# A change to a kernel

A Trainium2 kernel in raw Bass. Each change is traced through the code before it is run; then its result is given, and at the end why.

## The inputs

From the reference program:

~~~python
D_MODEL = 1024
BATCH = 1
SEQ = 256
DEPTH = 1
N_MIXERS = 2
RMS_EPS = 1e-6
GN_EPS = 1e-6
NEG_INF = -1e30
NSA_HEADS = 16
NSA_HEAD_DIM = 64
NSA_KV_GROUPS = 4
NSA_Q_PER_GROUP = NSA_HEADS // NSA_KV_GROUPS
NSA_WIDTH = NSA_HEADS * NSA_HEAD_DIM
NSA_KV_WIDTH = NSA_KV_GROUPS * NSA_HEAD_DIM
CMP_BLOCK = 32
CMP_STRIDE = 16
CMP_HIDDEN = 256
SLC_BLOCK = 64
SLC_TOPN = 16
SLC_Q_BLOCK = 32
WIN_SIZE = 512
WIN_Q_BLOCK = 128
FORCED_SCORE = 1e3
NSA_PROJ = NSA_WIDTH + 6 * NSA_KV_WIDTH + 3 * NSA_HEADS + 3 * NSA_WIDTH
REL_BUCKETS = 32
REL_MAX_DIST = 128
RET_HEADS = 4
RET_QK_DIM = 256
RET_V_DIM = 512
RET_QK_WIDTH = RET_HEADS * RET_QK_DIM
RET_WIDTH = RET_HEADS * RET_V_DIM
RET_CHUNK = 128
ROPE_BASE = 10000.0
RET_PROJ = 2 * RET_QK_WIDTH + 2 * RET_WIDTH
DEPTH_2 = 2
D_MIX = D_MODEL
SB_WIDTH = D_MIX // 2
CONV_WIDTH = D_MIX - SB_WIDTH
SB_HEAD_DIM = 64
SB_HEADS = SB_WIDTH // SB_HEAD_DIM
CONV_K = 3
Q_BLOCK = 128
D_FF = 7 * D_MODEL // 2
N_EXPERTS = 8
TOP_K = 2
def setup_inputs(seed=0):
    out = dict(first_inputs(seed))
    for name, value in second_inputs(seed + 1).items():
        if name != "x":
            out[name + "_2"] = value
    return out
def setup_inputs(seed=0):
    import zlib
    import numpy as np
    out = dict(_drawn_inputs(seed))
    spreads = {}
    factors = {'q_norm_g_2': 5.585,
     'k_norm_g_2': 4.736,
     'conv_b_2': 3.216,
     'attn_out_g_2': 2.892,
     'ple_norm_g_2': 81.075,
     'conv_out_g_2': 3.533,
     'ffn_norm_g_2': 4.069}
    for name, (base, spread) in spreads.items():
        noise = np.random.default_rng([zlib.crc32(name.encode()), seed]).standard_normal(out[name].shape)
        drawn = base * np.exp(spread * noise) if base else spread * noise
        out[name] = __import__('jax').numpy.asarray(drawn.astype(out[name].dtype))
    for name, factor in factors.items():
        out[name] = (out[name] * factor).astype(out[name].dtype)
    return out
~~~

## The kernel

This version passes the check below. Parts that the changes do not touch are left out, as marked.

~~~python
from contextlib import ExitStack
import numpy as np
import concourse.bass as bass
from concourse import mybir
F32 = mybir.dt.float32
F32R = mybir.dt.float32r
I32 = mybir.dt.int32
U32 = mybir.dt.uint32
ALU = mybir.AluOpType
ACT = mybir.ActivationFunctionType
AX = mybir.AxisListType.X
P = 128
S = 256
NT = S // P
D = 1024
KD = D // P
NB = 512
KU = 4
NH, DH, NG = 16, 64, 4
# ... lines 20 to 29 left out
FF = 3584
NFB = FF // NB
NE = 8
EPS = 1e-6
RAW = 6
SPL = 3
AHEAD = SPL - 1
UNITS_ROUND = 2 * NFB * 2 + FF // (KU * P) * 2
# ... lines 38 to 49 left out
def weight_units():
    def block(m, c0, n=NB, kt=KD):
        return [(m, k, min(KU, kt - k), c0, n) for k in range(0, kt, KU)]
# ... lines 53 to 65 left out
    for b in range(6):
        nsa += block("nsa_w_in", Z0 + b * NB)
    nsa += block("nsa_w_out", 0) + block("nsa_w_out", NB)
    def mix(i):
        out = []
        for b in range(6):
# ... lines 72 to 79 stand in the diff
    at, out = 0, {}
    for name, n in (("kv_c", 2), ("q", 4), ("kv_s", 2), ("kv_w", 2), ("gate", 1), ("cmp", 4), ("z", 12),
                    ("nsa_out", 4), ("in0", 12), ("o0", 4), ("ffn0", UNITS_ROUND), ("ple0", 6), ("in1", 12),
                    ("o1", 4), ("ffn1", UNITS_ROUND)):
        out[name] = at
        at += n
    out["ple1"] = out["ffn1"]
    return out
def build(nc, t, out):
    U = first_unit_of()
    B = {}
# ... lines 91 to 94 left out
        B[name] = nblk
        nblk += n
    z_blocks = range(B["z"], B["z"] + 6)
    B["ple1"] = B["ffn1"]
    block_end = {}
    for name, n, units in (("kv_c", 1, 2), ("q", 2, 2), ("kv_s", 1, 2), ("kv_w", 1, 2), ("gate", 1, 1),
                           ("cmp", 2, 2), ("z", 6, 2), ("nsa_out", 2, 2), ("in0", 6, 2), ("o0", 4, 1),
                           ("ffn0", BLOCKS_ROUND, 2), ("in1", 6, 2), ("o1", 4, 1), ("ffn1", BLOCKS_ROUND, 2)):
# ... lines 103 to 108 stand in the diff
    assert len(before) == U["ffn1"] and len(per_round) == UNITS_ROUND
    with ExitStack() as ctx:
        def sb(name, shape, dt=F32, scope=ctx):
            return scope.enter_context(nc.sbuf_tensor(name, shape, dt))
        def fill(name, used, scope=ctx):
# ... lines 114 to 118 left out
        whi = sb("whi", [P, SPL, KU * NB], F32R)
# ... lines 120 to 122 left out
        xh = sb("xh", [P, KD, S], F32R)
        xl = sb("xl", [P, KD, S], F32R)
# ... lines 125 to 141 left out
        with ExitStack() as nsa:
# ... lines 143 to 157 left out
            gate = sb("gate", [P, NT, 3 * NH], scope=nsa)
# ... lines 159 to 201 left out
        with ExitStack() as ff:
            gt = sb("gt", [P, NT, NB], scope=ff)
            ht = sb("ht", [P, NT, NB], scope=ff)
            pt_in = sb("pt_in", [P, 2, S], scope=ff)
            with ExitStack() as a:
                hTh = sb("hTh", [P, FF // P, S], F32R, scope=a)
                hTl = sb("hTl", [P, FF // P, S], F32R, scope=a)
                zeros = sb("zeros", [P, D], scope=a)
# ... lines 210 to 216 stand in the diff
                xin = sb("xin", [P, D], scope=a)
                pick = sb("pick", [P, NT, P], scope=a)
                lg = sb("lg", [P, NT, NE], scope=a)
# ... lines 220 to 226 left out
                ends = sb("ends", [P, 2, NT], scope=a)
                rowi = sb("rowi", [P, 2, NT], U32, scope=a)
                rowy = sb("rowy", [P, 2, NT], U32, scope=a)
# ... lines 230 to 243 stand in the diff
        y_dram = [nc.dram_tensor(f"y_scratch{half}", [2 * NE + 1, P, NB], F32, kind="Internal").ap() for half in range(2)]
        per = {}
        def sem(name, each_round=0):
            per[name] = each_round
            return ctx.enter_context(nc.semaphore(name))
        unit_loaded = [sem(f"unit_loaded{s}", 16 * UNITS_ROUND // RAW) for s in range(RAW)]
        high_done, low_done, half_used = (sem(n, 2 * UNITS_ROUND) for n in ("high_done", "low_done", "half_used"))
        banks_free = [sem(f"banks_free{i}", BLOCKS_ROUND // 2) for i in range(2)]
# ... lines 252 to 259 left out
        rows_ready = sem("rows_ready")
        dispatched = sem("dispatched")
        rows_stored = [sem(f"rows_stored{half}", 16) for half in range(2)]
# ... lines 263 to 269 stand in the diff
        gather_low = sem("gather_low", 2)
        rounds_known = sem("rounds_known")
        h_half = sem("h_half")
        stored = sem("stored")
# ... lines 274 to 332 left out
        ph_done = sem("ph_done")
# ... lines 334 to 363 left out
        p_loaded = sem("p_loaded")
        pl_done = sem("pl_done")
        class Prog:
            def __init__(self):
                self.r, self.n, self.split, self.post = None, 0, 0, False
            def at(self, semaphore, n):
# ... lines 370 to 376 stand in the diff
                return self.at(banks_free[b % 2], count)
        def pair(b):
            return 2 * (b % 2)
# ... lines 380 to 394 left out
        def factor(T):
            return st[:, 8 + T:9 + T]
        def unit_columns(v, post):
            if (v >= U["ffn1"]) != post:
                return KU * NB if v >= U["o1"] else before[v][2] * before[v][4]
            _, _, nk, _, n = after[v - U["ffn1"]] if post else before[v]
# ... lines 401 to 405 left out
        def _(sp):
            g = Prog()
            sp.dma_start(part("first"), t["small"][:, 0:FIRST]).then_inc(first_gain_loaded, 16)
            for half in range(2):
                c = slice(half * KU, (half + 1) * KU)
                sp.dma_start(xt[:, c], t["xt"][:, c]).then_inc(xt_loaded[half], 16)
            def load(u, unit, e=None):
                n = unit[2] * unit[4]
                s = u % RAW
                if u >= RAW:
                    sp.wait_ge(low_done, g.at(low_done, 2 * (u - RAW + 1)))
                src = t["w_moe"][bass.ds(e, 1), u - U["ffn1"], :, 0:n].rearrange("a p n -> p (a n)") \
                    if e is not None else t["w_fixed"][u if not g.post else u - U["ple1"] + len(before), :, 0:n]
                sp.dma_start(raw[:, s, 0:n], src).then_inc(unit_loaded[s], 16)
            for u, unit in enumerate(before):
                load(u, unit)
# ... lines 422 to 428 stand in the diff
                g.r = r
                for j, unit in enumerate(per_round):
                    load(U["ffn1"] + j, unit, e)
                    if j == NFB:
                        for half in range(2):
                            store(half, r, rows_stored[half])
                    if j == 2 * NFB:
                        sp.wait_ge(dispatched, 64)
                        sp.wait_ge(gathered, g.at(gathered, 2))
                        sp.dma_start(xin[:], tokens_dram[bass.ds(r + 1, 1)].rearrange("a p d -> p (a d)"))\
                            .then_inc(xin_loaded, 16)
            with sp.Fori(0, NE) as r:
                round_loads(r, r)
            g.r = None
            sp.wait_ge(rounds_known, 1)
            rounds = sp.value_load(nround[0:1, 0:1], min_val=NE, max_val=2 * NE)
            with sp.If(rounds > NE):
# ... lines 446 to 462 stand in the diff
                pool.dma_start(dst, src).then_inc(semaphore, 16)
            small(oh_loaded, oh[:], t["c_onehot"])
# ... lines 465 to 469 left out
            pool.dma_start(bias_dram, revb[:].unsqueeze(1).broadcast_to([NH, P, LREV])).then_inc(rev_stored, 16)
# ... lines 471 to 476 left out
            for i in range(2):
                pool.wait_ge(mixl_done, 2 * i + 2)
                small(p_loaded, pt_in[:], t["pt"][i])
                if i == 0:
                    pool.wait_ge(hidden_high, 1)
                    pool.memset(zeros[:], 0.0).then_inc(zeros_set, 1)
                    pool.wait_ge(zeros_set, 1)
                    pool.dma_start(tokens_dram.rearrange("a p d -> p a d"),
                                   zeros[:].unsqueeze(1).broadcast_to([P, 2 * NE + 1, D])).then_inc(rows_cleared, 16)
                    for half in range(2):
                        pool.dma_start(y_dram[half][NE + 1:2 * NE + 1].rearrange("a p n -> p a n"),
                                       zeros[:, 0:NB].unsqueeze(1).broadcast_to([P, NE, NB]))\
                            .then_inc(rows_cleared, 16)
            pool.wait_ge(router_logits, 1)
            pool.memset(yo[:], 0.0).then_inc(y_copied, 2)
            pool.wait_ge(rows_cleared, 48)
            pool.wait_ge(rows_ready, 1)
            for T in range(NT):
                for k in range(2):
# ... lines 496 to 509 stand in the diff
            def step(ins):
                g.n += 1
                ins.then_inc(act_step, 1)
                act.wait_ge(act_step, g.n)
            AC = nc.scalar.activation
            def split_to(u):
                while g.split <= u:
                    v = g.split
                    n = unit_columns(v, g.post)
                    act.wait_ge(unit_loaded[v % RAW], g.at(unit_loaded[v % RAW], 16 * (v // RAW + 1)))
                    for half in range(2):
                        if v >= SPL:
                            last = half if unit_columns(v - SPL, g.post) == n else 1
                            act.wait_ge(half_used, g.at(half_used, 2 * (v - SPL) + last + 1))
                        c = slice(half * n // 2, (half + 1) * n // 2)
                        AC(whi[:, v % SPL, c], raw[:, v % RAW, c], ACT.Copy).then_inc(high_done, 1)
                    g.split += 1
            def root(k):
                unused = sg[:].rearrange("p a r n -> p (a r n)").rearrange("p (t d) -> p t d", t=NT) if k == 0 else tok
                for i in range(NT):
                    ins = AC(unused[:, i, :], h[:, i, :], ACT.Square, accum_out=st[:, i:i + 1])
                step(ins)
                AC(st[:, 2:4], st[:, 0:2], ACT.Sqrt, scale=1.0 / D, bias=epst[:, 0:1])\
                    .then_inc(root_done, 1)
            def turned_high(k, half):
                act.wait_ge(h_turned, 2 * k + half - 1)
                for j in range(half * KU, (half + 1) * KU):
                    ins = AC(xh[:, j, :], turned_place(k, j), ACT.Copy, scale=gains[:, k, j:j + 1])
                ins.then_inc(xh_done, 1)
# ... lines 539 to 544 stand in the diff
                    c = slice(half * NB, (half + 1) * NB)
                    for T in range(NT):
                        if half and T == 0:
                            act.wait_ge(h_row, 1)
                        else:
                            act.wait_ge(banks_free[b % 2], g.freed(b))
# ... lines 551 to 568 left out
            def start(k, u):
                split_to(u)
                turned_high(k, 0)
                split_to(u + 1)
                turned_high(k, 1)
                root(k)
# ... lines 575 to 578 left out
            def evac(b, dst, src=None, func=ACT.Copy):
                act.wait_ge(half_used, g.through(b))
                AC(dst, both(b) if src is None else src, func).then_inc(banks_free[b % 2], 1)
            def evac_scaled(b, k, dst, n=NB, func=ACT.Copy):
                act.wait_ge(half_used, g.through(b))
                act.wait_ge(factor_done, k + 1)
                for T in range(NT):
                    ins = AC(dst[:, T], ps[:, pair(b) + T, 0:n], func, scale=factor(T))
                ins.then_inc(banks_free[b % 2], 1)
# ... lines 588 to 599 left out
            AC(revb[:], ps[0:NH, 4, 0:LREV], ACT.Copy).then_inc(rev_ready, 1)
# ... lines 601 to 604 left out
            for T in range(NT):
                for s in range(2):
                    ins = AC(kc2[:, T, :, s, :], ps[:, pair(b) + T, :].rearrange("p (g d) -> p g d", d=DH), ACT.Copy,
                             scale=factor(T))
# ... lines 609 to 613 left out
            AC(xwh[:], xw[:], ACT.Copy).then_inc(window_high, 1)
            for i in range(2):
# ... lines 616 to 624 left out
                if i == 0:
                    act.wait_ge(q_turned, 1)
                    AC(flat(qT[:]), flat(ps[:, 4:8, :]), ACT.Copy).then_inc(qT_done, 1)
# ... lines 628 to 631 left out
            AC(kT[:].rearrange("p a g n -> p (a g n)"), flat(ps[:, 4:8, :]), ACT.Copy).then_inc(kT_done, 1)
# ... lines 633 to 638 left out
            AC(lc[:], lc[:], ACT.Exp, scale=SC).then_inc(cmp_exp, 1)
# ... lines 640 to 687 left out
            def dense():
                ub, bb = U["ffn0"], B["ffn0"]
                for f in range(NFB):
                    split_to(ub + 4 * f + 1 + AHEAD)
                    if f == 0:
                        act.wait_ge(factor_spread, 2)
                        AC(dense_cols, ps[:, 4, 0:S], ACT.Copy).then_inc(factor_copied, 1)
                    b = bb + 2 * f
                    act.wait_ge(banks_free[b % 2], g.freed(b))
# ... lines 697 to 699 left out
                    AC(flat(hTh[:, f * KU:(f + 1) * KU, :]), flat(ht[:]), ACT.Copy).then_inc(hidden_high, 1)
                split_to(ub + UNITS_ROUND - 1)
            def expert(last_extra):
                ub, bb, fb = U["ffn1"], B["ffn1"], NFB
                def turn(f):
                    act.wait_ge(hidden_turned, g.at(hidden_turned, f + 1))
                    AC(mTh[:, f * KU:(f + 1) * KU, :], ps[:, 6 + f % 2, :].rearrange("p (k n) -> p k n", k=KU),
                       ACT.Copy).then_inc(hidden_high, 1)
                for f in range(NFB):
# ... lines 709 to 711 left out
                    act.wait_ge(banks_free[(b - 1) % 2], g.freed(b - 1))
                    AC(gt[:, 0, :], ps[:, pair(b), :], ACT.Silu).then_inc(banks_free[b % 2], 1)
# ... lines 714 to 721 left out
            def mix(i):
                start(3 * i + 1, U[f"in{i}"])
                ib, iu = B[f"in{i}"], U[f"in{i}"]
                for j in range(2):
                    split_to(iu + 2 * j + 1 + AHEAD)
                    evac_scaled(ib + j, 3 * i + 1, qk[:, j])
                    if j == 0:
                        act.wait_ge(factor_spread, 2 * i + 1)
                        AC(factor_cols, ps[:, 4, 0:S], ACT.Copy).then_inc(factor_copied, 1)
# ... lines 731 to 760 left out
                act.wait_ge(banks_free[(ib + 5) % 2], g.freed(ib + 5))
# ... lines 762 to 767 left out
                AC(st[:, 26:28], st[:, 24:26], ACT.Sqrt, scale=1.0 / NB, bias=epst[:, 0:1]).then_inc(mix_root, 1)
# ... lines 769 to 777 left out
                for j in range(2):
                    ins = AC(xh[:, mix_tile(2 + j), :].rearrange("p (t n) -> p t n", t=NT), pv_place(j), ACT.Copy,
                             scale=ogain[:, i, 2 + j:3 + j])
                ins.then_inc(mixh_done, 1)
                for j in range(2):
                    ins = AC(mixs[:, 2 + j, :].rearrange("p (t n) -> p t n", t=NT), pv_place(j), ACT.Square)
# ... lines 784 to 805 stand in the diff
            for T in range(NT):
                ins = AC(gw[:, T], gw[:, T], ACT.Exp, scale=factor(T))
            ins.then_inc(gate_exp, 1)
            def split_gathered(n):
                for half in range(2):
                    act.wait_ge(gathered, g.at(gathered, 2 * n + half + 1))
# ... lines 812 to 816 left out
            rounds = act.value_load(nround[0:1, 0:1], min_val=NE, max_val=2 * NE)
            with act.Fori(0, rounds) as r:
                g.r = r
                expert(lambda: split_gathered(1))
                for half in range(2):
                    act.wait_ge(rows_stored[half], g.at(rows_stored[half], 16))
                for half in range(2):
                    act.wait_ge(half_used, g.at(half_used, 2 * (U["ffn1"] + UNITS_ROUND - 1 + half)))
                    AC(yo[:, half * NB:(half + 1) * NB], ps[:, 4 + half, :], ACT.Copy).then_inc(y_copied, 1)
                assert g.split == U["ffn1"] + UNITS_ROUND + 2
# ... lines 827 to 833 stand in the diff
            def step(ins):
                g.n += 1
                ins.then_inc(dve_step, 1)
                dve.wait_ge(dve_step, g.n)
            V = nc.vector
            def split_to(u):
                while g.split <= u:
                    v = g.split
                    n = unit_columns(v, g.post)
                    for half in range(2):
                        dve.wait_ge(high_done, g.at(high_done, 2 * v + half + 1))
                        c = slice(half * n // 2, (half + 1) * n // 2)
                        V.tensor_tensor(wlo[:, v % SPL, c], raw[:, v % RAW, c], whi[:, v % SPL, c].bitcast(F32),
                                        ALU.subtract).then_inc(low_done, 1)
                    g.split += 1
            def invert_root(k):
                dve.wait_ge(root_done, k + 1)
                V.reciprocal(st[:, 8:10], st[:, 2:4]).then_inc(factor_done, 1)
            def turned_low(k, half):
                dve.wait_ge(xh_done, 2 * nth(k) + half + 1)
                for j in range(half * KU, (half + 1) * KU):
                    ins = V.scalar_tensor_tensor(out=xl[:, j, :], in0=turned_place(k, j),
                                                 scalar=gains[:, k, j:j + 1], in1=xh[:, j, :].bitcast(F32),
                                                 op0=ALU.mult, op1=ALU.subtract)
                ins.then_inc(xl_done, 1)
# ... lines 859 to 895 left out
            V.tensor_tensor(xwl[:], xw[:], xwh[:].bitcast(F32), ALU.subtract).then_inc(window_low, 1)
# ... lines 897 to 1040 left out
            def dense():
                ub, bb = U["ffn0"], B["ffn0"]
# ... lines 1043 to 1080 left out
            def expert(extra):
                ub, bb = U["ffn1"], B["ffn1"]
# ... lines 1083 to 1107 left out
            def mix(i):
# ... lines 1109 to 1119 left out
                for j in range(2):
# ... lines 1121 to 1129 left out
                    V.tensor_tensor(v, v, qk_ss[:, j].rearrange("p t h -> p (t h)").unsqueeze(2)
                                    .broadcast_to([P, NT * SH, DH]), ALU.mult).then_inc(qk_normed, 1)
# ... lines 1132 to 1139 left out
                dve.wait_ge(banks_free[(ib + 3) % 2], g.freed(ib + 3))
# ... lines 1141 to 1157 left out
                dve.wait_ge(banks_free[(ib + 3) % 2], g.freed(ib + 3))
# ... lines 1159 to 1162 left out
                dve.wait_ge(banks_free[b % 2], g.freed(b))
# ... lines 1164 to 1180 left out
                def low_part(j0, j1, src, semaphore):
# ... lines 1182 to 1187 left out
                    ins.then_inc(semaphore, 1)
# ... lines 1189 to 1204 left out
                V.tensor_copy(st[:, 24:26], ps[:, pair(B[f"o{i}"] + 1), 0:NT]).then_inc(conv_sums_copied, 1)
# ... lines 1206 to 1219 left out
                dve.wait_ge(banks_free[(B[f"o{i}"]) % 2], g.freed(B[f"o{i}"]))
                dve.wait_ge(banks_free[(B[f"o{i}"] + 1) % 2], g.freed(B[f"o{i}"] + 1))
                step(V.reciprocal(st[:, 28:30], st[:, 26:28]))
                if i == 0:
                    for j in range(2):
                        add_part(B["o0"] + 2 + j)
                        split_to(nu + j)
# ... lines 1227 to 1232 stand in the diff
                    dve.wait_ge(router_squares, 1)
                    V.tensor_scalar(st[:, 36:38], st[:, 32:34], 1.0 / D, EPS, ALU.mult, ALU.add)\
# ... lines 1235 to 1273 stand in the diff
            step(V.tensor_copy(lg[:].rearrange("p t e -> p (t e)"), ps[:, 4, 0:NT * NE]))
            other = lg[:].unsqueeze(2).broadcast_to([P, NT, NE, NE])
            own = lg[:].unsqueeze(3).broadcast_to([P, NT, NE, NE])
            lower = tril8.rearrange("p (a b) -> p a b", a=NE).unsqueeze(1).broadcast_to([P, NT, NE, NE])
# ... lines 1278 to 1303 left out
            def make_rows():
# ... lines 1305 to 1319 left out
                V.tensor_scalar(rowy[:, 1], ends[:, 1], 1.0, None, ALU.subtract).then_inc(rows_ready, 1)
# ... lines 1321 to 1323 left out
            def split_gathered(n):
                for half in range(2):
                    dve.wait_ge(gather_high, g.at(gather_high, 2 * n + half + 1))
# ... lines 1327 to 1343 left out
            rounds = dve.value_load(nround[0:1, 0:1], min_val=NE, max_val=2 * NE)
            with dve.Fori(0, rounds) as r:
# ... lines 1346 to 1365 stand in the diff
            mm = nc.tensor.matmul
            def turn(dst, src, idn=None):
                return nc.tensor.transpose(dst, src, ident if idn is None else idn)
            def split_view(u, nk, n):
                s = u % SPL
                return (whi[:, s, 0:nk * n].rearrange("p (k n) -> p k n", k=nk),
                        wlo[:, s, 0:nk * n].rearrange("p (k n) -> p k n", k=nk))
            def products(u, nk, n, hi, lo, k0, outs, first, last, middle=None, halves=(0, 1)):
                wh, wl = split_view(u, nk, n)
                for half in halves:
# ... lines 1376 to 1378 left out
                    pe.wait_ge(high_done, g.at(high_done, 2 * u + half + 1))
# ... lines 1380 to 1383 left out
                    pe.wait_ge(low_done, g.at(low_done, 2 * u + half + 1))
# ... lines 1385 to 1388 left out
            def tile_of(x):
                return lambda k, T: x[:, k, T * P:(T + 1) * P]
            def block(u, b, hi, lo, kt=KD, n=NB, nt=NT, units=None, norm=None, between=None):
                bank = pair(b)
                outs = [ps[:, bank + T, 0:n] for T in range(nt)]
                start_block(b)
                ku = units or KU
                nu = -(-kt // ku)
                for i in range(nu):
                    if norm is not None:
                        pe.wait_ge(xl_done, 2 * nth(norm) + i + 1)
                    if i and between:
                        between()
                    products(u + i, min(ku, kt - i * ku), n, hi, lo, i * ku, outs, i == 0, i == nu - 1,
                             (lambda: turn_rows(norm, 1)) if norm and i == 0 else None)
            def start_block(b):
                back = b - 2 if b - 2 not in z_blocks else B["z"] - (2 if (b - B["z"]) % 2 == 0 else 1)
                if back >= 0:
                    pe.wait_ge(banks_free[back % 2], g.freed(back))
# ... lines 1408 to 1413 left out
            def turn_rows(k, half):
                if k == 1:
                    pe.wait_ge(h_ready, half + 1)
                elif k in (2, 5):
                    b = B[f"o{k // 3}"] + 2 + half
                    if (k, half) == (5, 1):
                        pe.wait_ge(h_row, 1)
                    else:
                        pe.wait_ge(banks_free[b % 2], g.freed(b))
                elif k == 3:
                    pe.wait_ge(h_ready, 2 + half + 1)
                elif k == 4:
                    pe.wait_ge(h_half, half + 1)
                elif k == 6:
                    pe.wait_ge(h_combined, half + 1)
                js = range(half * KU, (half + 1) * KU)
                if (k, half) == (5, 1):
                    pairs = [(j, T) for T in range(NT) for j in js]
                else:
                    pairs = [(j, T) for j in js for T in range(NT)]
                for j, T in pairs:
                    if (k, half, j, T) == (5, 1, KU, 1):
                        pe.wait_ge(banks_free[b % 2], g.freed(b))
                    ins = turn(turned_place(k, j)[:, T * P:(T + 1) * P], h[:, T, j * P:(j + 1) * P])
                ins.then_inc(h_turned, 1)
# ... lines 1439 to 1447 left out
            X = (tile_of(xh), tile_of(xl))
            block(U["kv_c"], B["kv_c"], *X, norm=0)
            block(U["q"], B["q"], *X)
            pe.wait_ge(banks_free[(B["kv_c"]) % 2], g.freed(B["kv_c"]))
# ... lines 1452 to 1593 left out
            def unit_T(u, b, v, norm=None):
# ... lines 1595 to 1598 left out
                wh, wl = split_view(u, KU, NB)
                for half in range(2):
# ... lines 1601 to 1604 left out
                    for k in ks:
                        kk = v * KU + k
# ... lines 1607 to 1612 left out
                    for k in ks:
                        kk = v * KU + k
# ... lines 1615 to 1619 left out
            def dense():
                ub, bb = U["ffn0"], B["ffn0"]
# ... lines 1622 to 1637 left out
            def expert(x, hx, extra):
                ub, bb = U["ffn1"], B["ffn1"]
# ... lines 1640 to 1654 left out
                for k0 in range(0, nk, KU):
                    if k0 == 0:
                        pe.wait_ge(hidden_low, g.at(hidden_low, 2 * NFB - 1))
                        pe.wait_ge(y_copied, g.at(y_copied, 2))
# ... lines 1659 to 1662 left out
                    if k0 == nk - KU:
                        pe.wait_ge(hidden_low, g.at(hidden_low, 2 * NFB))
# ... lines 1665 to 1667 left out
            def mix(i):
                turn_rows(3 * i + 1, 0)
                ib, iu = B[f"in{i}"], U[f"in{i}"]
                for j in range(3):
                    block(iu + 2 * j, ib + j, *X, norm=3 * i + 1 if j == 0 else None)
                    if j == 0:
                        pe.wait_ge(factor_diag_done, 2 * i + 1)
                        mm(ps[:, 4, 0:S], ones, factor_diag, start=True, stop=True).then_inc(factor_spread, 1)
# ... lines 1676 to 1749 left out
                project(2, (0,))
                pe.wait_ge(mix_squares, 2 * i + 2)
                pe.wait_ge(mixl_done, 2 * i + 2)
# ... lines 1753 to 1778 stand in the diff
                    for T in range(NT):
# ... lines 1780 to 1787 stand in the diff
            mm(ps[:, 1, 0:NE], order[:, 0, :], sel[:, 0, :], start=True, stop=True)
            mm(ps[:, 1, NE:2 * NE], order[:, 0, :], sel[:, 1, :], start=True, stop=False)
# ... lines 1790 to 1796 stand in the diff
                for half in range(2):
                    for j in range(half * KU, (half + 1) * KU):
                        ins = turn(gathered_place(j), xin[:, j * P:(j + 1) * P])
# ... lines 1800 to 1809 left out
            rounds = pe.value_load(nround[0:1, 0:1], min_val=NE, max_val=2 * NE)
            G = (lambda k, T: xgh[:, k, :], lambda k, T: xgl[:, k, :])
            M = (lambda k, T: mTh[:, k, :], lambda k, T: mTl[:, k, :])
            with pe.Fori(0, rounds) as r:
                g.r = r
                pe.wait_ge(gather_low, g.at(gather_low, 1))
# ... lines 1816 to 1822 stand in the diff
    if _slot % 4 == 1 and _slot > 1:
        NSA_ORDER.append(("y", 2 + (_slot - 5) // 4))
    if _slot < 16:
# ... lines 1826 to 1848 left out
def packed_weights(given):
    def unit(u):
        name, k0, nk, c0, n = u
        m = given[name[0]][name[1]] if isinstance(name, tuple) else given[name][0]
        rows = m[k0 * P:(k0 + nk) * P, c0:c0 + n].reshape(nk, P, n).transpose(1, 0, 2).reshape(P, nk * n)
        return rows
    before, per_round, after = weight_units()
    fixed = np.zeros((len(before) + len(after), P, KU * NB), np.float32)
    for i, u in enumerate(before + after):
        rows = unit(u)
        fixed[i, :, 0:rows.shape[1]] = rows
    moe = np.empty((NE, len(per_round), P, KU * NB), np.float32)
    for j, (name, k0, nk, c0, n) in enumerate(per_round):
        rows = given[name][0][:, k0 * P:(k0 + nk) * P, c0:c0 + n].reshape(NE, nk, P, n)
# ... lines 1863 to 1892 left out
    return np.ascontiguousarray(np.concatenate(list(parts.values()), axis=1), np.float32)
# ... lines 1894 to 1925 left out
~~~

## The check

Each version is built for the chip and then run in the instruction-level simulator with its race detector on. The run must end, and the outputs must be finite and agree with the reference within bounds. A version can fail by a data race, a semaphore race, a deadlock, NaN or inf, wrong values, a read of memory that it has not written, or a refusal by the build. The simulator fills memory that was never written with NaN and refuses most reads of bytes that still belong to an earlier tile. The race detector takes semaphore waits and drains, with what follows from them, as order. Queue order serves between TensorE's matmuls and transposes, except in the row-tile case below; on another engine it does not order a compute instruction's write after an earlier compute instruction's read, whatever the distance. It also counts as data races, when nothing orders them, two engines on one PSUM bank and 32-partition quadrant, reads included; two matmuls from different row tiles of one tiling mode into one bank and quadrant; and two Pool instructions in which different Q7 cores both read or both write the same 16 partitions, the cores being counted from each operand's start partition. A wait on an engine's compute instruction covers its earlier compute instructions. Most reads of SBUF or PSUM bytes last written under another tensor's name are refused, padding included.

## Change 1, to the kernel above

~~~diff
--- before.py
+++ after.py
@@ -72,8 +72,9 @@
             out += block(("w_in_2", i), b * NB)
         return out + [(("w_o_2", i), k, KU, c, NB) for k in (KU, 0) for c in (0, NB)]
     def ple(i):
-        return (block(("ple_gate_w_2", i), 0) + block(("ple_gate_w_2", i), NB)
-                + block(("ple_proj_w_2", i), 0, kt=2) + block(("ple_proj_w_2", i), NB, kt=2))
+        gate = block(("ple_gate_w_2", i), 0) + block(("ple_gate_w_2", i), NB)
+        proj = block(("ple_proj_w_2", i), 0, kt=2) + block(("ple_proj_w_2", i), NB, kt=2)
+        return proj + gate if i else gate + proj
     before = nsa + mix(0) + ffn("dense_w1_2", "dense_w3_2", "dense_w2_2") + ple(0) + mix(1)
     return before, ffn("moe_w1_2", "moe_w3_2", "moe_w2_2"), ple(1)
 def first_unit_of():
@@ -103,6 +104,7 @@
         for j in range(n):
             block_end[B[name] + j] = U[name] + (j + 1) * units
     ple_end = [2, 4, 5, 6]
+    last_ple_end = [1, 2, 4, 6]
     for j in range(4):
         block_end[B["ple0"] + j] = U["ple0"] + ple_end[j]
     before, per_round, after = weight_units()
@@ -210,7 +212,9 @@
             with ExitStack() as a:
                 mTh = sb("mTh", [P, FF // P, P], F32R, scope=a)
                 mTl = sb("mTl", [P, FF // P, P], F32R, scope=a)
-                router_x = sb("router_x", [P, KD, S], scope=a)
+                with ExitStack() as c:
+                    router_x = sb("router_x", [P, KD, S], scope=c)
+                y_low = sb("y_low", [P, NT, D], scope=a)
                 xgh = sb("xgh", [P, KD, P], F32R, scope=a)
                 xgl = sb("xgl", [P, KD, P], F32R, scope=a)
                 yo = sb("yo", [P, D], scope=a)
@@ -230,14 +234,14 @@
                 gk = sb("gk", [P, 2, NT], scope=a)
                 cnt = sb("cnt", [P, NE + 4], scope=a)
                 order = sb("order", [P, 2, P], F32R, scope=a)
-            with ExitStack() as a:
-                sb("hidden_words", [P, 2 * FF], scope=a)
-                yg = sb("yg", [P, 2, NT, D], scope=a)
+                p_high_1 = sb("p_high_1", [P, 2, S], F32R, scope=a)
+                p_low_1 = sb("p_low_1", [P, 2, S], F32R, scope=a)
             with ExitStack() as a:
                 ptTh = sb("ptTh", [P, 2, S], F32R, scope=a)
                 ptTl = sb("ptTl", [P, 2, S], F32R, scope=a)
                 pg = sb("pg", [P, 2, NT, NB], scope=a)
-                pm = sb("pm", [P, NT, NB], scope=a)
+                pm = sb("pm", [P, 2, NT, NB], scope=a)
+                y_last = sb("y_last", [P, NT, D], scope=a)
         ps = ctx.enter_context(nc.psum_tensor("ps", [P, 8, NB], F32))
         bias_dram = nc.dram_tensor("bias_scratch", [NH, P, LREV], F32, kind="Internal").ap()
         tokens_dram = nc.dram_tensor("tokens_scratch", [2 * NE + 1, P, D], F32, kind="Internal").ap()
@@ -263,7 +267,13 @@
         xin_loaded = sem("xin_loaded", 16)
         last_stored = [sem(f"last_stored{half}") for half in range(2)]
         y_copied = sem("y_copied", 2)
+        low_rows_stored = sem("low_rows_stored")
+        low_fetched = sem("low_fetched")
+        low_added = sem("low_added")
         y_fetched = [sem(f"y_fetched{half}") for half in range(2)]
+        gate_row = sem("gate_row")
+        gate_row_made = sem("gate_row_made")
+        h_last = sem("h_last")
         h_combined = sem("h_combined")
         gathered = sem("gathered", 2)
         gather_high = sem("gather_high", 2)
@@ -370,7 +380,7 @@
                 k = per[semaphore.name]
                 return n if self.r is None or not k else self.r * k + n
             def through(self, b):
-                end = block_end[b] if not (self.post and b >= B["ple1"]) else U["ple1"] + ple_end[b - B["ple1"]]
+                end = block_end[b] if not (self.post and b >= B["ple1"]) else U["ple1"] + last_ple_end[b - B["ple1"]]
                 return self.at(half_used, 2 * end)
             def freed(self, b):
                 count = len([x for x in range(b % 2, b + 1, 2) if x not in z_blocks])
@@ -422,7 +432,7 @@
                 if u == 2:
                     sp.dma_start(h[:], t["x"][0].rearrange("(t p) d -> p t d", p=P)).then_inc(x_loaded, 16)
             def store(half, n, semaphore):
-                sp.wait_ge(y_copied, g.at(y_copied, 2))
+                sp.wait_ge(y_copied, g.at(y_copied, half + 1))
                 sp.dma_start(y_dram[half][bass.ds(n, 1)].rearrange("a p n -> p (a n)"),
                              yo[:, half * NB:(half + 1) * NB]).then_inc(semaphore, 16)
             def round_loads(r, e):
@@ -446,17 +456,21 @@
                 with sp.Fori(NE, 2 * NE) as r:
                     round_loads(r, r - NE)
             g.r = rounds
+            for half in range(2):
+                sp.wait_ge(rows_stored[half], g.at(rows_stored[half], 0))
+            sp.sem_inc(low_rows_stored, 1)
             g.post = True
             for j, unit in enumerate(after):
+                if j == 4:
+                    for half in range(2):
+                        store(half, rounds, last_stored[half])
                 load(U["ple1"] + j, unit)
-            for half in range(2):
-                store(half, rounds, last_stored[half])
-            for j in range(2):
-                sp.wait_ge(h_half, 3 + j)
-                c = slice(j * NB, (j + 1) * NB)
-                sp.dma_start(out[0][:, c].rearrange("(t p) d -> p t d", p=P), h[:, :, c])\
-                    .then_inc(stored, 16)
-            sp.wait_ge(stored, 32)
+            sp.wait_ge(h_half, 3)
+            sp.dma_start(out[0][:, 0:NB].rearrange("(t p) d -> p t d", p=P), h[:, :, 0:NB]).then_inc(stored, 16)
+            for T in range(NT):
+                sp.wait_ge(h_last, T + 1)
+                sp.dma_start(out[0][T * P:(T + 1) * P, NB:D], h[:, T, NB:D]).then_inc(stored, 16)
+            sp.wait_ge(stored, 48)
         @block_.gpsimd
         def _(pool):
             def small(semaphore, dst, src):
@@ -496,14 +510,24 @@
                     pool.indirect_dma_start(tokens_dram.rearrange("a p d -> (a p) d"),
                                             bass.IndirectOffsetOnAxis(ap=rowi[:, k, T:T + 1], axis=0),
                                             tok[:, T, :], None).then_inc(dispatched, 16)
+            def fetch(k, T, half, dst, semaphore):
+                pool.indirect_dma_start(dst[:, T, half * NB:(half + 1) * NB], None,
+                                        y_dram[half].rearrange("a p n -> (a p) n"),
+                                        bass.IndirectOffsetOnAxis(ap=rowy[:, k, T:T + 1], axis=0))\
+                    .then_inc(semaphore, 16)
+            pool.wait_ge(low_rows_stored, 1)
+            for T in range(NT):
+                for half in range(2):
+                    fetch(0, T, half, y_low, low_fetched)
+            pool.wait_ge(low_fetched, 64)
+            for T in range(NT):
+                ins = nc.gpsimd.scalar_tensor_tensor(out=h[:, T, :], in0=y_low[:, T, :], scalar=gk[:, 0, T:T + 1],
+                                                     in1=h[:, T, :], op0=ALU.mult, op1=ALU.add)
+            ins.then_inc(low_added, 1)
             for half in range(2):
                 pool.wait_ge(last_stored[half], 16)
                 for T in range(NT):
-                    for k in range(2):
-                        pool.indirect_dma_start(yg[:, k, T, half * NB:(half + 1) * NB], None,
-                                                y_dram[half].rearrange("a p n -> (a p) n"),
-                                                bass.IndirectOffsetOnAxis(ap=rowy[:, k, T:T + 1], axis=0))\
-                            .then_inc(y_fetched[half], 16)
+                    fetch(1, T, half, y_last, y_fetched[half])
         @block_.scalar
         def _(act):
             g = Prog()
@@ -539,6 +563,9 @@
             def start_router(u):
                 AC(order[:], part("square")[:, 4 * P:6 * P].rearrange("p (a n) -> p a n", a=2), ACT.Copy)\
                     .then_inc(order_set, 1)
+                split_to(u)
+                act.wait_ge(p_loaded, 32)
+                AC(p_high_1[:], pt_in[:], ACT.Copy).then_inc(ph_done, 1)
                 split_to(u + 1)
                 for half in range(2):
                     b = B["o1"] + 2 + half
@@ -784,22 +811,38 @@
                 ins.then_inc(mix_squares, 1)
                 act.wait_ge(mix_sums, 2 * i + 2)
                 AC(st[:, 26:28], ps[:, 7, 0:NT], ACT.Sqrt, scale=1.0 / NB, bias=epst[:, 0:1]).then_inc(mix_root, 1)
-            def ple(i):
-                ub, bb = U[f"ple{i}"], B[f"ple{i}"]
-                start(3 * i + 3, ub)
+            def ple():
+                ub, bb = U["ple0"], B["ple0"]
+                start(3, ub)
                 for j in range(2):
                     split_to(min(ub + 2 * j + 1 + AHEAD, ub + 5))
                     b = bb + j
-                    evac_scaled(b, 3 * i + 3, pg[:, j], func=ACT.Sigmoid)
+                    evac_scaled(b, 3, pg[:, j], func=ACT.Sigmoid)
                     if j == 0:
-                        act.wait_ge(p_loaded, 16 * (i + 1))
+                        act.wait_ge(p_loaded, 16)
                         AC(ptTh[:], pt_in[:], ACT.Copy).then_inc(ph_done, 1)
                 split_to(ub + 5)
+            def last_ple():
+                ub, bb = U["ple1"], B["ple1"]
+                split_to(ub + 2)
+                evac(bb, pm[:, 0])
+                split_to(ub + 3)
+                evac(bb + 1, pm[:, 1])
+                turned_high(6, 0)
+                split_to(ub + 4)
+                turned_high(6, 1)
+                root(6)
+                split_to(ub + 5)
+                evac_scaled(bb + 2, 6, pg[:, 0], func=ACT.Sigmoid)
+                b = bb + 3
+                for T in range(NT):
+                    act.wait_ge(gate_row, T + 1)
+                    AC(pg[:, 1, T], ps[:, pair(b) + T, :], ACT.Sigmoid, scale=factor(T)).then_inc(gate_row_made, 1)
             act.wait_ge(con_loaded, 16)
             mix(0)
             start(2, U["ffn0"])
             dense()
-            ple(0)
+            ple()
             mix(1)
             start_router(U["ffn1"])
             act.wait_ge(logit_shift, 1)
@@ -827,7 +870,7 @@
             g.r = rounds
             g.split = U["ffn1"] + 2
             g.post = True
-            ple(1)
+            last_ple()
         @block_.vector
         def _(dve):
             g = Prog()
@@ -1227,6 +1270,8 @@
                         turned_low(k, j)
                 else:
                     split_to(nu)
+                    dve.wait_ge(ph_done, 2)
+                    V.tensor_tensor(p_low_1[:], pt_in[:], p_high_1[:].bitcast(F32), ALU.subtract).then_inc(pl_done, 1)
                     add_part(B["o1"] + 2)
                     split_to(nu + 1)
                     router_columns(0)
@@ -1235,39 +1280,66 @@
                         .then_inc(router_mean, 1)
                     add_part(B["o1"] + 3)
                     router_columns(1)
-            def ple(i):
-                ub, bb = U[f"ple{i}"], B[f"ple{i}"]
+            def ple():
+                ub, bb = U["ple0"], B["ple0"]
                 split_to(ub)
-                turned_low(3 * i + 3, 0)
+                turned_low(3, 0)
                 split_to(ub + 1)
-                turned_low(3 * i + 3, 1)
+                turned_low(3, 1)
                 split_to(ub + 2)
-                invert_root(3 * i + 3)
+                invert_root(3)
                 split_to(ub + 3)
-                dve.wait_ge(ph_done, i + 1)
+                dve.wait_ge(ph_done, 1)
                 V.tensor_tensor(ptTl[:], pt_in[:], ptTh[:].bitcast(F32), ALU.subtract).then_inc(pl_done, 1)
                 for j in range(2):
                     split_to(min(ub + 2 * j + 1 + AHEAD, ub + 5))
                 for j in range(2):
                     b = bb + 2 + j
-                    if i == 0 and j == 0:
+                    if j == 0:
                         split_to(ub + 6)
                     dve.wait_ge(banks_free[(b - 2) % 2], g.freed(b - 2))
                     dve.wait_ge(half_used, g.through(b))
-                    if i or j:
-                        dve.wait_ge(h_half, 2 * i + j)
-                    V.tensor_tensor(pm[:], ps[:, pair(b):pair(b) + 2, :], pg[:, j], ALU.mult)\
+                    if j:
+                        dve.wait_ge(h_half, 1)
+                    V.tensor_tensor(pm[:, 0], ps[:, pair(b):pair(b) + 2, :], pg[:, j], ALU.mult)\
                         .then_inc(banks_free[b % 2], 1)
                     dve.wait_ge(banks_free[b % 2], g.freed(b))
                     c = slice(j * NB, (j + 1) * NB)
-                    V.tensor_tensor(h[:, :, c], h[:, :, c], pm[:], ALU.add).then_inc(h_half, 1)
-                dve.wait_ge(h_half, 2 * i + 2)
+                    V.tensor_tensor(h[:, :, c], h[:, :, c], pm[:, 0], ALU.add).then_inc(h_half, 1)
+                dve.wait_ge(h_half, 2)
+            def add_last(half):
+                c = slice(half * NB, (half + 1) * NB)
+                dve.wait_ge(y_fetched[half], 32)
+                for T in range(NT):
+                    ins = V.scalar_tensor_tensor(out=h[:, T, c], in0=y_last[:, T, c], scalar=gk[:, 1, T:T + 1],
+                                                 in1=h[:, T, c], op0=ALU.mult, op1=ALU.add)
+                ins.then_inc(h_combined, 1)
+            def last_ple():
+                ub, bb = U["ple1"], B["ple1"]
+                split_to(ub + 2)
+                dve.wait_ge(low_added, 1)
+                add_last(0)
+                turned_low(6, 0)
+                add_last(1)
+                split_to(ub + 3)
+                turned_low(6, 1)
+                invert_root(6)
+                split_to(ub + 5)
+                b = bb + 2
+                dve.wait_ge(h_combined, 2)
+                dve.wait_ge(banks_free[b % 2], g.freed(b))
+                step(V.tensor_tensor(pm[:, 0], pm[:, 0], pg[:, 0], ALU.mult))
+                V.tensor_tensor(h[:, :, 0:NB], h[:, :, 0:NB], pm[:, 0], ALU.add).then_inc(h_half, 1)
+                for T in range(NT):
+                    dve.wait_ge(gate_row_made, T + 1)
+                    step(V.tensor_tensor(pm[:, 1, T], pm[:, 1, T], pg[:, 1, T], ALU.mult))
+                    V.tensor_tensor(h[:, T, NB:D], h[:, T, NB:D], pm[:, 1, T], ALU.add).then_inc(h_last, 1)
             mix(0)
             split_to(U["ffn0"] + 2)
             invert_root(2)
             spread_factor(2, dense_diag)
             dense()
-            ple(0)
+            ple()
             mix(1)
             invert_root(5)
             dve.wait_ge(router_logits, 1)
@@ -1346,20 +1418,9 @@
                 g.r = r
                 expert(lambda: split_gathered(1))
             g.r = rounds
-            for half in range(2):
-                c = slice(half * NB, (half + 1) * NB)
-                dve.wait_ge(y_fetched[half], 64)
-                for k in range(2):
-                    for T in range(NT):
-                        ins = V.scalar_tensor_tensor(out=h[:, T, c], in0=yg[:, k, T, c], scalar=gk[:, k, T:T + 1],
-                                                     in1=h[:, T, c], op0=ALU.mult, op1=ALU.add)
-                    if k == 0:
-                        step(ins)
-                ins.then_inc(h_combined, 1)
-            dve.wait_ge(h_combined, 2)
             g.split = U["ffn1"] + 2
             g.post = True
-            ple(1)
+            last_ple()
         @block_.tensor
         def _(pe):
             g = Prog()
@@ -1753,26 +1814,51 @@
                 sums(7, 0)
                 project(2, (1,))
                 project(3, middle=lambda: turn_rows(3 * i + 2, 0))
-            def ple(i):
-                ub, bb = U[f"ple{i}"], B[f"ple{i}"]
-                if i:
-                    turn_rows(6, 0)
-                block(ub, bb, *X, norm=3 * i + 3)
+            def ple():
+                ub, bb = U["ple0"], B["ple0"]
+                block(ub, bb, *X, norm=3)
                 block(ub + 2, bb + 1, *X)
-                pe.wait_ge(pl_done, i + 1)
+                pe.wait_ge(pl_done, 1)
                 for j in range(2):
                     block(ub + 4 + j, bb + 2 + j, tile_of(ptTh), tile_of(ptTl), kt=2)
+            def keep_busy(n, u):
+                for _ in range(n):
+                    mm(ps[:, 5, :], order[:, 1, :], whi[:, u % SPL, 0:NB], start=True, stop=True)
+            def last_ple():
+                ub, bb = U["ple1"], B["ple1"]
+                pe.wait_ge(pl_done, 2)
+                for j in range(2):
+                    block(ub + j, bb + j, tile_of(p_high_1), tile_of(p_low_1), kt=2)
+                pe.wait_ge(high_done, g.at(high_done, 2 * (ub + 2) + 2))
+                keep_busy(6, ub + 2)
+                turn_rows(6, 0)
+                block(ub + 2, bb + 2, *X, norm=6)
+                b = bb + 3
+                start_block(b)
+                for T in range(NT):
+                    o, rows = ps[:, pair(b) + T, :], slice(T * P, (T + 1) * P)
+                    for u in (ub + 4, ub + 5):
+                        wh, wl = split_view(u, KU, NB)
+                        pe.wait_ge(high_done, g.at(high_done, 2 * u + 2))
+                        for k in range(KU):
+                            kk = (u - ub - 4) * KU + k
+                            mm(o, xh[:, kk, rows], wh[:, k, :], start=kk == 0, stop=False)
+                            mm(o, xl[:, kk, rows], wh[:, k, :], start=False, stop=False)
+                        pe.wait_ge(low_done, g.at(low_done, 2 * u + 2))
+                        for k in range(KU):
+                            kk = (u - ub - 4) * KU + k
+                            ins = mm(o, xh[:, kk, rows], wl[:, k, :], start=False, stop=kk == KD - 1)
+                    ins.then_inc(gate_row, 1)
             mix(0)
             dense()
-            ple(0)
+            ple()
             mix(1)
-            def keep_busy(n):
-                for _ in range(n):
-                    mm(ps[:, 5, :], order[:, 1, :], whi[:, U["ffn1"] % SPL, 0:NB], start=True, stop=True)
             pe.wait_ge(order_set, 1)
+            pe.wait_ge(high_done, 2 * U["ffn1"] + 2)
             for half in range(2):
                 if half:
                     turn_rows(5, 1)
+                    keep_busy(4, U["ffn1"])
                 pe.wait_ge(router_x_act, half + 1)
                 pe.wait_ge(router_x_dve, half + 1)
                 for k in range(half * KU, (half + 1) * KU):
@@ -1780,8 +1866,7 @@
                         ins = mm(ps[:, 4, T * NE:(T + 1) * NE], router_x[:, k, T * P:(T + 1) * P], rw[:, k, :],
                                  start=k == 0 and T == 0, stop=k == KD - 1, skip_group_check=True)
             ins.then_inc(router_logits, 1)
-            pe.wait_ge(high_done, 2 * U["ffn1"] + 2)
-            keep_busy(6)
+            keep_busy(5, U["ffn1"])
             pe.wait_ge(banks_free[(B["o1"] + 2) % 2], g.freed(B["o1"] + 2))
             pe.wait_ge(banks_free[(B["o1"] + 3) % 2], g.freed(B["o1"] + 3))
             pe.wait_ge(sel_done, 1)
@@ -1790,7 +1875,7 @@
             mm(ps[:, 1, NE:2 * NE], order[:, 1, :], sel[:, 0, :], start=False, stop=True).then_inc(slots_counted, 1)
             mm(ps[:, 0, 0:NE], order[:, 1, :], sel[:, 0, :], start=True, stop=False)
             mm(ps[:, 0, 0:NE], order[:, 1, :], sel[:, 1, :], start=False, stop=True).then_inc(slots_counted, 1)
-            keep_busy(3)
+            keep_busy(3, U["ffn1"])
             def turn_tokens():
                 pe.wait_ge(xin_loaded, g.at(xin_loaded, 16))
                 pe.wait_ge(hidden_low, g.at(hidden_low, 2 * NFB))
@@ -1816,7 +1901,7 @@
                 expert(G, M, turn_tokens)
             g.r = rounds
             g.post = True
-            ple(1)
+            last_ple()
 NSA_ORDER = []
 for _slot in range(18):
     NSA_ORDER.append(("a", _slot))
~~~

### Trace

**Step 1. Hunks in order.**
- ple(1) units: two projection units come first, then four gate units. `last_ple_end` is [1,2,4,6].
- SBUF: `y_low` takes router_x's place. `p_high_1` and `p_low_1` are added at the end of the expert stack. `yg` goes, `pm` doubles and `y_last` is added.
- New semaphores: low_rows_stored, low_fetched, low_added, gate_row, gate_row_made, h_last.
- SP: `store` waits y_copied at half+1, the last stores move to j==4, and the output goes out in three DMAs.
- Pool: fetches k=0 rows early and adds them into h, then fetches k=1 rows.
- ACT and DVE: the second p split moves to the router. `last_ple` is new, with row-wise gating.
- PE: `last_ple` is new, and keep_busy (bank 5) moves.

**Step 2. Unit widths.** UNITS_ROUND = 28 + 14 = 42, a multiple of 6 and of 3. Units ub and ub+1 are split inside the last round with post false, so n = 2048, but the load now brings only 2*512 = 1024 columns. What are raw columns 1024:2048? They are left from units 36 and 37 of the last round, written under the name raw. PE uses only `whi[:, s, 0:nk * n]`, and no later load writes raw slots 0 and 1. For ub+3, n = 2048 against 1024 gives last = 1, the stricter wait. The widths cause no harm.

**Step 3. SP counts.** y_copied starts at 2 from the memset. Round r's copy of half h makes it 2+2r+h+1. After R rounds the store waits 2R+h+1, which is that same copy. In a round, ACT waits rows_stored before overwriting yo. low_rows_stored follows rows_stored ≥ 16R for both halves, so slots 0..R-1 have landed. The last-round loads are already issued, and stores R-1 were issued at j==7 of that round, so SP cannot hang there. Load j=4 waits low_done through ub-2, which is met.

**Step 4. Low rows.** Round e's result goes to slot e+1, and the last round's to slot R. If k=0 is the lower of two experts, it is never expert 7 and its slot is at most R-1. The lines filling rowy[:,0] are left out. `ends` suggests first and last expert but does not prove it. The early fetch and the store into slot R overlap in time on one DRAM tensor. If the ordering assumption holds, their actual rows differ.

**Step 5. y_last over mTl.** mTh and mTl take 14336 bytes each. The third stack is 2048+2048+8192+8192+8192 = 28672, so y_last is at 20480..28672, inside mTl. Half 0 is copied at half_used 2*(U+41), with unit 41 still possibly reading k 24..27: mTl bytes 26624..28672. Half 0 of y_last covers 20480..22528 and 24576..26624, clear of that. Half 1 waits until unit 41 is done. pm at 12288 meets mTh's k 24..27, but `evac(bb, pm[:, 0])` waits `g.through(b)` = 2*(ub+1), after unit 41.

**Step 6. y_low and h.** y_low is filled by four DMAs, 64 in all, before the Pool reads it. Its bytes last held router_x, read by PE long before the chain rows_stored, y_copied, half_used. The Pool adds have both operands in SBUF and start at partition 0. DVE waits `low_added` before `add_last(0)`. root(6) reads h after h_turned, which follows h_combined 2.

**Step 7. last_ple progress.** PE does bb and bb+1 with presplit units. ACT evacuates bb (half_used at ub+1), splits ub+3, and evacuates bb+1. PE waits high_done of ub+2, then h_combined 1. DVE gives it after low_added and y_fetched[0]. turned_high(6,0), turned_low(6,0), block(ub+2) and turn_rows(6,1) follow, then split ub+5 after unit ub+2. No cycle appears. keep_busy writes bank 5, which ACT read for yo half 1. The high_done of ub+2 comes after that copy on ACT and covers it.

**Step 8. Row gating.** For T=0 PE writes bank pair(b), for T=1 the next, so ACT's read of T=0 meets another bank. start_block waits freed(bb+1), which evac(bb+1) gives. First matmul kk==0 carries start. gate_row 1 and 2, gate_row_made 1 and 2, h_last 1 and 2 match; stored is 3*16 = 48. h_half reaches 3.

**Step 9. Router keep_busy.** Bank 5 is written after high_done of U["ffn1"] and router_x_dve ≥ 1, so ACT's work of mix(1) and DVE's reads of bank 5 in it are past. Logits lie in bank 4, and turn_rows(5) waits on block banks.

**Step 10. Where p_high_1 and p_low_1 lie.** First stack: hTh 28672, hTl 28672, so zeros is at 57344..61440. Expert stack: 28672, router_x to 36864, xgh 40960, xgl 45056, yo 49152, xin 53248, pick 54272, lg 54336. Then come hidden lines 220 to 226, small index tensors, and order (1024). Visible bytes end near 55472 before p_high_1. Thus p_low_1 starts at 57520 or later, inside zeros unless the hidden lines hold about 3900 bytes. Other visible router tensors are 16 to 1024 bytes each, so an overlap is probable.

Who reads zeros? The Pool's clears of tokens_dram (about 8.9 MB) and y_dram, counted by rows_cleared. Is their end awaited before `AC(p_high_1[:], pt_in[:], ACT.Copy)`? ACT waits `p_loaded, 32`. That load is issued later on the same queue, but `pool.wait_ge(rows_cleared, 48)` comes only after router_logits. DVE's write of p_low_1 waits ph_done 2, which rests on the same p_loaded. No printed line orders the clears' completion before either write.

Does queue order help? The Trainium skill's DMA page says a later descriptor on one engine's queue guarantees that earlier ones have finished reading, not writing. That softens the hazard on the chip, yet its stated ordering for a kernel author is the completion semaphore, and the checker takes semaphore waits as order. The finding is a write-after-read on zeros' bytes.

**Step 11. Space.** The expert stack grows 4096 bytes and ends near the first stack's 61440; the overall total cannot be formed.

**Step 12. Weighing.** Most of the change traces clean. The fault most likely met first is p_high_1/p_low_1 written over zeros while the clearing DMAs have no awaited completion. It depends on hidden sizes and on whether the detector counts a later DMA of one queue as covering an earlier one's reads. Second is the early fetch beside the last store in y_dram. A data race is forecast, with moderate confidence.

Verdict before the run: it fails with a data race (chance of passing: 45 in 100).

### Result

The version was refused by the build.

~~~text
ValueError: I-1130: Engine Pool is invalid for TensorScalarPtr instruction. Must be DVE. A scalar_tensor_tensor runs only on the Vector engine (DVE), and the compiler refuses the program. Use nc.vector.scalar_tensor_tensor
  line 2008, in kernel: build(nc, t, out)
  line 474, in build: @block_.gpsimd
  line 524, in _: ins = nc.gpsimd.scalar_tensor_tensor(out=h[:, T, :], in0=y_low[:, T, :], scalar=gk[:, 0, T:T + 1],
~~~

## Trying a fix

The message says that `scalar_tensor_tensor` becomes a TensorScalarPtr instruction, which only DVE may run, and points at the Pool block. Change 1 set it off with `ins = nc.gpsimd.scalar_tensor_tensor(...)`, the early sum of `y_low * gk[:, 0]` into `h`. Step 6 looked at that line's operands and not at its engine. The other printed calls of this form use `V`, which is DVE. A repair that keeps this work on Pool has to form the same product and sum with instructions that Pool can run. Two `tensor_tensor` instructions do so: `y_low` times the broadcast gates, in place, then `h` plus `y_low`. The second reads what the first wrote, so a wait must stand between them, and `low_added` then ends at 2. Moving the sum to DVE would also build, but would give up the early work on Pool.

~~~diff
--- before.py
+++ after.py
@@ -521,8 +521,8 @@
                     fetch(0, T, half, y_low, low_fetched)
             pool.wait_ge(low_fetched, 64)
-            for T in range(NT):
-                ins = nc.gpsimd.scalar_tensor_tensor(out=h[:, T, :], in0=y_low[:, T, :], scalar=gk[:, 0, T:T + 1],
-                                                     in1=h[:, T, :], op0=ALU.mult, op1=ALU.add)
-            ins.then_inc(low_added, 1)
+            nc.gpsimd.tensor_tensor(y_low[:], y_low[:], gk[:, 0, :].unsqueeze(2).broadcast_to([P, NT, D]), ALU.mult)\
+                .then_inc(low_added, 1)
+            pool.wait_ge(low_added, 1)
+            nc.gpsimd.tensor_tensor(h[:], h[:], y_low[:], ALU.add).then_inc(low_added, 1)
             for half in range(2):
                 pool.wait_ge(last_stored[half], 16)
@@ -1318,5 +1318,5 @@
                 ub, bb = U["ple1"], B["ple1"]
                 split_to(ub + 2)
-                dve.wait_ge(low_added, 1)
+                dve.wait_ge(low_added, 2)
                 add_last(0)
                 turned_low(6, 0)
~~~

Both Pool instructions take only SBUF tensors that start at partition 0, so each core keeps its own partitions. The product is finished before the sum, and DVE touches `h` only at count 2. No space is added. The open risks are faults that the refusal hid: the reuse of `zeros` bytes from step 10, which the later load on the same queue probably covers, the early fetch beside the last store in `y_dram`, and the new Pool and DVE programs. A pass is more likely than not. Chance of passing: 70 in 100.

The patched version passed the check.

The run confirms that Pool accepts the two `tensor_tensor` instructions and that nothing else fails the check; the patched version was not run on a chip. The patch cures the fault for the check and gives up no part of the change. The pass does not say which order covers the `zeros` bytes. In the forecast, "DVE touches `h` only at count 2" is true only of `last_ple`: `ple` already adds into `h[:, :, c]` on DVE.

## Why change 1 failed

The deciding rule, that the fused scalar-and-tensor instruction is for the Vector engine alone, comes from the message. Before the change the combine stood on that engine as `V.scalar_tensor_tensor`, so the rule was met. Pool does accept a plain product and a plain sum, as the patched version shows. The refused build said nothing of any order in the program; the later pass does.

On a chip. The build refuses this version, so no program exists and nothing reaches a chip.

The trace in hindsight. Step 6 failed: it closed the Pool line with "both operands in SBUF and start at partition 0". It checked memory and start partition but not whether Pool runs that opcode. The printed code gave a clue: every other printed `scalar_tensor_tensor` is on `V`, and the removed combine was too. That pattern gives suspicion; the rule itself is only in the message.

Step 10's forecast race is not borne out: the patched version leaves the placement of `p_high_1` and `p_low_1` and their waits unchanged, and it passes the race detector. The overlap rested on sizes not printed. If the bytes do overlap, the load counted by `p_loaded` comes later on the same queue as the clears, and within one ring a later packet's write comes after an earlier packet's read. Step 12's second candidate, the early fetch beside the last store in `y_dram`, also stands unchanged in the patched version. The verdict was right that the version fails but wrong about how.

Step 2 says that no later load writes "raw slots 0 and 1". `U["ffn1"]` sums to 111, so units ub and ub+1 use raw slots 3 and 4, while slots 0 and 1 are loaded later by ub+3 and ub+4. Its conclusion stands, since no later load writes slots 3 and 4.

Step 7's claim about `keep_busy(6, ub + 2)` holds. After the rounds `g.split = U["ffn1"] + 2`, so ub+2 is split in `last_ple`, after ACT's copies into `yo`, and by the check a wait on an engine's compute instruction covers its earlier compute instructions.

To carry over. When a change moves an instruction to another engine, check that this engine accepts that opcode with those operands before tracing its waits; here `scalar_tensor_tensor` was refused on Pool because it runs only on the Vector engine, while two separate `tensor_tensor` instructions, with a wait between them, built and passed.
